# A change to a kernel

A Trainium2 kernel in Tile for eight cores. Each change is traced through the code before it is run; then its result is given, and at the end why.

## The reference

~~~python
import jax, jax.numpy as jnp
from jax import lax
import numpy as np
D_MODEL = 1024
BATCH = 1
SEQ = 256
DEPTH = 2
HEAD_DIM = 64
N_ATTN_HEADS = 8
N_SGU_GROUPS = 8
ATTN_WIDTH = N_ATTN_HEADS * HEAD_DIM
SGU_WIDTH = N_SGU_GROUPS * HEAD_DIM
MIX_WIDTH = ATTN_WIDTH + SGU_WIDTH
IN_COLS = 3 * ATTN_WIDTH + N_ATTN_HEADS + 2 * SGU_WIDTH
Q_BLOCK = 128
CHUNK = 128
D_FF_DENSE = 2816
N_EXPERTS = 8
TOP_K = 2
D_FF_EXPERT = 3584
N_MOD = 6
EPS = 1e-6
N_DENSE = (DEPTH + 1) // 2
N_MOE = DEPTH // 2
kernel_name = "hybrid_fox_sgu_moe_block"
def rmsnorm(x, g):
    xf = x.astype(jnp.float32)
    y = xf * lax.rsqrt(jnp.mean(xf * xf, axis=-1, keepdims=True) + EPS)
    return (y * g.astype(jnp.float32)).astype(x.dtype)
def layernorm_nobias(x, g):
    xf = x.astype(jnp.float32)
    xc = xf - jnp.mean(xf, axis=-1, keepdims=True)
    y = xc * lax.rsqrt(jnp.mean(xc * xc, axis=-1, keepdims=True) + EPS)
    return (y * g.astype(jnp.float32)).astype(x.dtype)
def forgetting_attention(q, k, v, log_f):
    B, H, S, dh = q.shape
    nb = S // Q_BLOCK
    scale = HEAD_DIM ** -0.5
    L = jnp.cumsum(log_f, axis=-1)
    qb = q.reshape(B, H, nb, Q_BLOCK, dh).transpose(2, 0, 1, 3, 4)
    Lb = L.reshape(B, H, nb, Q_BLOCK).transpose(2, 0, 1, 3)
    k_pos = jnp.arange(S)
    def one_block(args):
        q_blk, L_blk, i = args
        q_pos = i * Q_BLOCK + jnp.arange(Q_BLOCK)
        logits = jnp.einsum('bhqd,bhkd->bhqk', q_blk, k).astype(jnp.float32) * scale
        logits = logits + L_blk[..., :, None] - L[..., None, :]
        logits = jnp.where(k_pos[None, :] <= q_pos[:, None], logits, -jnp.inf)
        p = jax.nn.softmax(logits, axis=-1).astype(v.dtype)
        return jnp.einsum('bhqk,bhkd->bhqd', p, v)
    out = lax.map(one_block, (qb, Lb, jnp.arange(nb)))
    return out.transpose(1, 2, 0, 3, 4).reshape(B, H, S, dh)
def spatial_gating(u, v, w_spatial, b_spatial):
    B, S, _ = u.shape
    nc = S // CHUNK
    causal = jnp.tril(jnp.ones((CHUNK, CHUNK), dtype=w_spatial.dtype))
    w = w_spatial * causal[None]
    vc = v.reshape(B, nc, CHUNK, N_SGU_GROUPS, HEAD_DIM)
    mixed = jnp.einsum('gts,bcsgd->bctgd', w, vc) + b_spatial.T[:, :, None]
    out = u.reshape(B, nc, CHUNK, N_SGU_GROUPS, HEAD_DIM) * mixed
    return out.reshape(B, S, SGU_WIDTH)
def token_mixer(h, w_in, b_forget, g_v, w_spatial, b_spatial, g_out_attn, g_out_sgu, w_out):
    B, S, _ = h.shape
    z = jnp.einsum('bsd,dc->bsc', h, w_in)
    o1 = ATTN_WIDTH
    o2 = 2 * ATTN_WIDTH
    o3 = 3 * ATTN_WIDTH
    o4 = o3 + N_ATTN_HEADS
    def heads(t):
        return t.reshape(B, S, N_ATTN_HEADS, HEAD_DIM).transpose(0, 2, 1, 3)
    q = heads(z[..., :o1])
    k = heads(z[..., o1:o2])
    v = heads(z[..., o2:o3])
    log_f = jax.nn.log_sigmoid(z[..., o3:o4].astype(jnp.float32)
                               + b_forget.astype(jnp.float32)).transpose(0, 2, 1)
    attn = forgetting_attention(q, k, v, log_f)
    attn = attn.transpose(0, 2, 1, 3).reshape(B, S, ATTN_WIDTH)
    uv = jax.nn.gelu(z[..., o4:])
    u = uv[..., :SGU_WIDTH]
    sv = layernorm_nobias(uv[..., SGU_WIDTH:], g_v)
    sgu = spatial_gating(u, sv, w_spatial, b_spatial)
    merged = jnp.concatenate([rmsnorm(attn, g_out_attn), rmsnorm(sgu, g_out_sgu)], axis=-1)
    return jnp.einsum('bsm,md->bsd', merged, w_out)
def swiglu(h, w_gate_up, w_down, d_ff):
    gu = jnp.einsum('...d,df->...f', h, w_gate_up)
    act = jax.nn.silu(gu[..., :d_ff]) * gu[..., d_ff:]
    return jnp.einsum('...f,fd->...d', act, w_down)
def moe_swiglu(h, w_router, w_gate_up_exp, w_down_exp):
    B, S, D = h.shape
    xt = h.reshape(B * S, D)
    logits = jnp.einsum('nd,de->ne', xt, w_router).astype(jnp.float32)
    top_vals, top_idx = lax.top_k(logits, TOP_K)
    top_w = jax.nn.softmax(top_vals, axis=-1)
    gates = jnp.sum(jax.nn.one_hot(top_idx, N_EXPERTS, dtype=jnp.float32) * top_w[..., None], axis=1)
    gates = gates.astype(h.dtype)
    out = jnp.zeros_like(xt)
    for e in range(N_EXPERTS):
        out = out + gates[:, e:e + 1] * swiglu(xt, w_gate_up_exp[e], w_down_exp[e], D_FF_EXPERT)
    return out.reshape(B, S, D)
def setup_float32(seed: int = 0) -> dict:
    key = jax.random.key(0)
    ks = jax.random.split(key, 24)
    f32 = jnp.float32
    D = D_MODEL
    def nrm(k, shape, scale):
        return jax.random.normal(k, shape, f32) * scale
    def gain(k, shape):
        return 1.0 + 0.02 * jax.random.normal(k, shape, f32)
    return {
        "x": jax.random.normal(ks[0], (BATCH, SEQ, D), f32),
        "c": jax.random.normal(ks[1], (BATCH, D), f32),
        "w_ada": nrm(ks[2], (DEPTH, D, N_MOD * D), 0.1 * D ** -0.5),
        "b_ada": nrm(ks[3], (DEPTH, N_MOD * D), 0.01),
        "g_pre_mix": gain(ks[4], (DEPTH, D)),
        "g_post_mix": gain(ks[5], (DEPTH, D)),
        "g_pre_ffn": gain(ks[6], (DEPTH, D)),
        "g_post_ffn": gain(ks[7], (DEPTH, D)),
        "w_in": nrm(ks[8], (DEPTH, D, IN_COLS), D ** -0.5),
        "b_forget": jax.random.uniform(ks[9], (DEPTH, N_ATTN_HEADS), f32, 1.0, 5.0),
        "g_v": gain(ks[10], (DEPTH, SGU_WIDTH)),
        "w_spatial": nrm(ks[11], (DEPTH, N_SGU_GROUPS, CHUNK, CHUNK), 0.5 * CHUNK ** -0.5),
        "b_spatial": 1.0 + nrm(ks[12], (DEPTH, N_SGU_GROUPS, CHUNK), 0.1),
        "g_out_attn": gain(ks[13], (DEPTH, ATTN_WIDTH)),
        "g_out_sgu": gain(ks[14], (DEPTH, SGU_WIDTH)),
        "w_out": nrm(ks[15], (DEPTH, MIX_WIDTH, D), MIX_WIDTH ** -0.5),
        "w_gate_up_dense": nrm(ks[16], (N_DENSE, D, 2 * D_FF_DENSE), D ** -0.5),
        "w_down_dense": nrm(ks[17], (N_DENSE, D_FF_DENSE, D), D_FF_DENSE ** -0.5),
        "w_router": nrm(ks[18], (N_MOE, D, N_EXPERTS), D ** -0.5),
        "w_gate_up_exp": nrm(ks[19], (N_MOE, N_EXPERTS, D, 2 * D_FF_EXPERT), D ** -0.5),
        "w_down_exp": nrm(ks[20], (N_MOE, N_EXPERTS, D_FF_EXPERT, D), D_FF_EXPERT ** -0.5),
    }
def reference_float32(x, c, w_ada, b_ada, g_pre_mix, g_post_mix, g_pre_ffn, g_post_ffn,
              w_in, b_forget, g_v, w_spatial, b_spatial, g_out_attn, g_out_sgu, w_out,
              w_gate_up_dense, w_down_dense, w_router, w_gate_up_exp, w_down_exp):
    c_act = jax.nn.silu(c)
    for l in range(DEPTH):
        mod = jnp.einsum('bd,dm->bm', c_act, w_ada[l]) + b_ada[l]
        sh_m, sc_m, gt_m, sh_f, sc_f, gt_f = [m[:, None, :] for m in jnp.split(mod, N_MOD, axis=-1)]
        h = rmsnorm(x, g_pre_mix[l]) * (1.0 + sc_m) + sh_m
        y = token_mixer(h, w_in[l], b_forget[l], g_v[l], w_spatial[l], b_spatial[l],
                        g_out_attn[l], g_out_sgu[l], w_out[l])
        x = x + (1.0 + gt_m) * rmsnorm(y, g_post_mix[l])
        h = rmsnorm(x, g_pre_ffn[l]) * (1.0 + sc_f) + sh_f
        if l % 2 == 0:
            y = swiglu(h, w_gate_up_dense[l // 2], w_down_dense[l // 2], D_FF_DENSE)
        else:
            y = moe_swiglu(h, w_router[l // 2], w_gate_up_exp[l // 2], w_down_exp[l // 2])
        x = x + (1.0 + gt_f) * rmsnorm(y, g_post_ffn[l])
    return x
_drawn_inputs = setup_float32
def setup_float32(seed=0):
    import zlib
    import numpy as np
    out = dict(_drawn_inputs(seed))
    spreads = {}
    factors = {'g_v': 2.96}
    for name, (base, spread) in spreads.items():
        noise = np.random.default_rng([zlib.crc32(name.encode()), seed]).standard_normal(out[name].shape)
        drawn = base * np.exp(spread * noise) if base else spread * noise
        out[name] = __import__('jax').numpy.asarray(drawn.astype(out[name].dtype))
    for name, factor in factors.items():
        out[name] = (out[name] * factor).astype(out[name].dtype)
    return out
def setup_inputs():
    return {k: jnp.asarray(v).astype(jnp.bfloat16) for k, v in setup_float32(0).items()}
def reference(**inputs):
    out = reference_float32(**{k: v.astype(jnp.float32) for k, v in inputs.items()})
    return jax.tree.map(lambda v: v.astype(jnp.bfloat16), out)
~~~

## The kernel

This version passes the check below. Parts that the changes do not touch are left out, as marked.

~~~python
from contextlib import ExitStack
from concourse import mybir, bass
from concourse.masks import make_identity
A = ("core_a", "core_b", "hbm")
BF = mybir.dt.bfloat16
F16 = mybir.dt.float16
F32 = mybir.dt.float32
U32 = mybir.dt.uint32
ACT = mybir.ActivationFunctionType
OP = mybir.AluOpType
AX = mybir.AxisListType
EPS = 1e-6
RG = [list(range(8))]
LNEXP = "natural_log_exp_and_others"
GELU = "gelu_apprx_tanh_and_others"
SILU = "silu_and_others"
GC = 0.044715
GS = 2 * 0.7978845608028654
def input_shard_spec():
    return {
        "b_forget": (None, A),
        "g_v": (None, A),
        "w_spatial": (None, A, None, None),
        "b_spatial": (None, A, None),
        "g_out_attn": (None, A),
        "g_out_sgu": (None, A),
        "w_down_dense": (None, A, None),
        "w_gate_up_exp": (None, "core_a", None, None),
        "w_down_exp": (None, "core_a", ("core_b", "hbm"), None),
    }
def kernel(tc, ins, outs):
    nc = tc.nc
    out = outs[0]
    pid = nc.sync.partition_id()
# ... lines 35 to 43 left out
    ):
# ... lines 45 to 48 left out
        def psum(shape, dt=F32):
            if front_open:
                return pp.tile(shape, dt, name="ps", tag="ps")
            return psx(shape, dt)
        epst = cp.tile([128, 1], F32, name="epst")
        nc.vector.memset(epst[:], EPS)
        def table(name):
            nc.scalar.preload_act_table_set(name)
        def rsqrt(dst, src, scale):
            nc.scalar.activation(dst, src, ACT.Ln, scale=scale, bias=epst[:])
            nc.scalar.activation(dst, dst, ACT.Exp, scale=-0.5)
        queue = []
        def enqueue(dst, srcv):
            queue.append((dst, srcv))
        def release(n, after=None):
            for _ in range(n):
                if not queue:
                    return
                dst, srcv = queue.pop(0)
                if callable(dst):
                    dst = dst()
                d = nc.sync.dma_start(out=dst, in_=srcv)
                if after is not None:
                    tc.add_manual_dep(d.ins, after.ins.name,
                                      mybir.DependencyInfo(mybir.DependencyClass.Sync, mybir.DependencyReason.DATA))
        def warm(n, after=None):
            for i in range(n):
                mm = nc.tensor.matmul(wps[:], lhsT=wrm[:, 0:128], rhs=wrm[:], start=True, stop=True)
                if i == 0 and after is not None:
                    tc.add_manual_dep(mm.ins, after.ins.name,
                                      mybir.DependencyInfo(mybir.DependencyClass.Sync, mybir.DependencyReason.DATA))
        cstk = wk.tile([8, 128], BF, name="cstk", tag="dq0")
        nc.sync.dma_start(out=cstk[:], in_=ins["c"].rearrange("o (k p) -> (o k) p", p=128))
        xnat = wk.tile([128, 2, 1024], BF, name="xnat", tag="xnat")
        nc.sync.dma_start(out=xnat[:], in_=ins["x"][0].rearrange("(b p) d -> p b d", p=128))
        adasrc = [ins["w_ada"][l].rearrange("(k p) f -> p k f", p=128) for l in range(2)]
        wa0a = wk.tile([128, 8, 256], BF, name="wa0a", tag="ed1")
        nc.sync.dma_start(out=wa0a[:], in_=adasrc[0][:, :, bass.ds(pid * 256, 256)])
        stka = wk.tile([18, 128], BF, name="stka", tag="dq1")
        stk = cp.tile([96, 128], BF, name="stk")
        stkb = wk.tile([10, 128], BF, name="stkb", tag="G1")
        PTb = cp.tile([128, 10], F32, name="PTb")
        def b_ada(dst, l, o, st):
            nc.sync.dma_start(out=dst, in_=ins["b_ada"][l][bass.ds(pid * st + o, st)].rearrange("(k p) -> k p", p=128))
        b_ada(stka[0:2, :], 0, 0, 256)
        nc.sync.dma_start(out=stka[2:18, :], in_=ins["g_pre_mix"].rearrange("l (k p) -> (l k) p", p=128))
        def mixer_w(l):
            wn = wk.tile([128, 8, 132], BF, name=f"wn{l}", tag="wn")
            wt = wk.tile([128, 8, 192], BF, name=f"wt{l}", tag="wt")
            wo = wk.tile([128, 1024], BF, name=f"wo{l}", tag="wo")
            s = ins["w_in"][l].rearrange("(k p) f -> p k f", p=128)
            enqueue(wn[:, :, 64:128], s[:, :, bass.ds(pid * 64 + 2056, 64)])
            enqueue(wn[:, :, 128:129], s[:, :, bass.ds(pid + 1536, 1)])
            for dst, o in ((wt[:, :, 0:64], 0), (wt[:, :, 64:128], 1544), (wt[:, :, 128:192], 512), (wn[:, :, 0:64], 1024)):
                enqueue(dst, s[:, :, bass.ds(pid * 64 + o, 64)])
            enqueue(wo[64:128, :], ins["w_out"][l][bass.ds(pid * 64 + 512, 64), :])
            enqueue(wo[0:64, :], ins["w_out"][l][bass.ds(pid * 64, 64), :])
            return wn, wt, wo
        mw = [mixer_w(0), None]
        release(3)
        bfg = cp.tile([128, 2], BF, name="bfg")
        nc.sync.dma_start(out=bfg[:], in_=ins["b_forget"].rearrange("l o -> (l o)").partition_broadcast(128))
        wsp = cp.tile([128, 2, 128], BF, name="wsp")
        nc.sync.dma_start(out=wsp[:], in_=ins["w_spatial"].rearrange("l g t s -> t (l g) s"))
        bsb = cp.tile([128, 2, 128], BF, name="bsb")
        xo_nat = wk.tile([32, 1024], BF, name="xo_nat", tag="xo_nat")
        small = [(stk[16 * i:16 * i + 16, :], ins[g].rearrange("l (k p) -> (l k) p", p=128))
                 for i, g in enumerate(["g_post_mix", "g_pre_ffn", "g_post_ffn"])]
        small += [(stk[48:50, 0:64], ins["g_out_attn"][:, :]), (stk[48:50, 64:128], ins["g_out_sgu"][:, :]),
                  (stk[50:52, 0:64], ins["g_v"][:, :]), (stk[50:52, 64:128], ins["g_v"][:, :]),
                  (bsb[:], ins["b_spatial"].rearrange("l g t -> (l g) t").partition_broadcast(128)),
                  (xo_nat[:], ins["x"][0][bass.ds(pid * 32, 32), :])]
        small += [(stkb[o:o + n, :], ins["b_ada"][l][bass.ds(pid * n * 128 + c, n * 128)].rearrange("(k p) -> k p", p=128))
                  for l, o, n, c in ((0, 0, 4, 2048), (1, 4, 6, 0))]
        wa0b = wk.tile([128, 8, 512], BF, name="wa0b", tag="eg0")
        for h in range(2):
            enqueue(wa0b[:, 4 * h:4 * h + 4, :], adasrc[0][:, 4 * h:4 * h + 4, bass.ds(pid * 512 + 2048, 512)])
        wdg = [wk.tile([128, 8, 352], BF, name=f"wdg{w}", tag=("eg1", "ed2")[w]) for w in range(2)]
        gsrc = ins["w_gate_up_dense"][0].rearrange("(k p) f -> p k f", p=128)
        for w in range(2):
            enqueue(wdg[w][:], gsrc[:, :, bass.ds(pid * 352 + 2816 * w, 352)])
        wdd = wk.tile([128, 3, 1024], BF, name="wdd", tag="oh")
        dsrc = ins["w_down_dense"][0]
        enqueue(wdd[:, 0:2, :], dsrc[0:256, :].rearrange("(c p) d -> p c d", p=128))
        enqueue(wdd[0:96, 2, :], dsrc[256:352, :])
        wa1 = wk.tile([128, 8, 768], BF, name="wa1", tag="eg2")
        for h in range(4):
            enqueue(wa1[:, 2 * h:2 * h + 2, :], adasrc[1][:, 2 * h:2 * h + 2, bass.ds(pid * 768, 768)])
        mw[1] = mixer_w(1)
        wr_b = cp.tile([128, 8, 8], BF, name="wr_b")
        enqueue(wr_b[:], ins["w_router"][0].rearrange("(k p) e -> p k e", p=128))
        FG = ((0, 2), (2, 2), (4, 3))
        ew = {}
        def expert_loads(e, pool):
            s1 = ins["w_gate_up_exp"][0][e].rearrange("(k p) f -> p k f", p=128)
            s2 = ins["w_down_exp"][0][e].rearrange("(c p) d -> p c d", p=128)
            def tiles(g, cn):
                def f():
                    if (e, g) not in ew:
                        ew[e, g] = (pool.tile([128, 8, 2, cn * 128], BF, name=f"eg{g}", tag=f"eg{g}"),
                                    pool.tile([128, cn, 1024], BF, name=f"ed{g}", tag=f"ed{g}"))
                    return ew[e, g]
                return f
# ... lines 152 to 162 left out
        wrm = cp.tile([128, 512], BF, name="wrm")
        nc.vector.memset(wrm[:], 0.0)
        wps = pw.tile([128, 512], F32, name="wps")
        id32 = cp.tile([128, 128], F32, name="id32")
        make_identity(nc, id32[:])
        idb = cp.tile([128, 128], BF, name="idb")
        nc.vector.tensor_copy(idb[:], id32[:])
        idh = cp.tile([128, 128], F16, name="idh")
        nc.vector.tensor_copy(idh[:], id32[:])
        onesb = cp.tile([128, 128], BF, name="onesb")
        nc.vector.memset(onesb[:], 1.0)
        ones64 = cp.tile([128, 128], BF, name="ones64")
        nc.vector.memset(ones64[:], 1.0 / 64)
        onesh = cp.tile([128, 128], F16, name="onesh")
# ... lines 177 to 180 left out
        csil = cp.tile([128, 8], F32, name="csil")
# ... lines 182 to 184 left out
        chl = cp.tile([128, 8, 2], F16, name="chl")
        nc.vector.tensor_copy(chl[:, :, 0], csil[:])
        nc.vector.tensor_tensor(chl[:, :, 1], csil[:], chl[:, :, 0], op=OP.subtract)
        uo = wk.tile([128, 256], F32, name="uo", tag="t1")
# ... lines 189 to 191 left out
        uoh = cp.tile([128, 256], F16, name="uoh")
        nc.vector.tensor_copy(uoh[:], uo[:])
        cb32 = wk.tile([128, 256], F32, name="cb32", tag="hfa")
# ... lines 195 to 197 left out
        cbb = cp.tile([128, 256], BF, name="cbb")
        nc.vector.tensor_copy(cbb[:], cb32[:])
        iot = wk.tile([128, 256], F32, name="iot", tag="t2")
        nc.gpsimd.iota(iot[:], pattern=[[1, 256]], base=1, channel_multiplier=0, allow_small_or_imprecise_dtypes=True)
        ioth = cp.tile([128, 256], F16, name="ioth")
        nc.vector.tensor_copy(ioth[:], iot[:])
        sv = cp.tile([128, 2, 128], F16, name="sv")
        nc.gpsimd.memset(sv[:, :, 0:64], 0.0)
        shf = cp.tile([32, 224], F16, name="shf")
        nc.vector.memset(shf[:], 0.0)
        nc.vector.tensor_copy(shf[:, 96:128], id32[0:32, 0:32])
        qtab = cp.tile([128, 4], F32, name="qtab")
# ... lines 210 to 212 left out
        qf = cp.tile([128, 2], F32, name="qf")
        ss = wk.tile([128, 2], F32, name="ss")
        xsq = wk.tile([128, 2, 1024], BF, name="xsq", tag="hT")
# ... lines 216 to 218 left out
        xr = wk.tile([128, 2], F32, name="xr")
        rsqrt(xr[:], ss[:], 1.0 / 1024)
        def mod_part(name, w, n, bias, cc, i, ma):
            pm = psum([128, n, 2])
            for j in range(n):
                for k in range(8):
                    nc.tensor.matmul(pm[:, j, :], lhsT=w[:, k, j * 128:(j + 1) * 128], rhs=chl[:, k, :],
                                     start=(k == 0), stop=(k == 7))
            mm = cp.tile([128, n], F32, name=f"mm{name}")
            nc.vector.tensor_reduce(mm[:], pm[:], axis=AX.X, op=OP.add)
            fin = nc.vector.tensor_tensor(mm[:], mm[:], bias() if callable(bias) else bias, op=OP.add)
            inc = cc.remote_dma_broadcast_einops(ma[:], mm[:], remote_sem=cc.sems[i], repeat="R p j -> S p R j")
            return inc, fin
        def phase(*tiles):
            return tc.collective(replica_groups=RG, shared_outs=[t[:] for t in tiles], sems=len(tiles))
        def mixer_tiles():
            return [wk.tile([128, 8, 4], F32, name="stg", tag="stg")] + [
                wk.tile([128, 8, 288], F16, name=f"rc{i}", tag=f"rc{'AS'[i]}") for i in range(2)]
        def affine(name, g, sc):
            t = cp.tile([128, 8], F32, name=name)
            nc.vector.scalar_tensor_tensor(t[:], sc, 1.0, g, op0=OP.add, op1=OP.mult)
            return t[:]
        PTa = cp.tile([128, 18], F32, name="PTa")
        def first_bias():
            pTa = psum([128, 18], BF)
            nc.tensor.transpose(pTa[:], stka[:], idb[0:18, 0:18])
            nc.vector.tensor_copy(PTa[:], pTa[:])
            return PTa[:, 0:2]
        X = cp.tile([128, 8, 32], F32, name="X")
        PT = cp.tile([128, 52], F32, name="PT")
        wspT = [cp.tile([128, 128], BF, name=f"wspT{l}") for l in range(2)]
        bfg32 = cp.tile([128, 2], F32, name="bfg32")
        def late_setup():
            pws = psum([128, 2, 128], BF)
            for l in range(2):
                nc.tensor.transpose(pws[:, l, :], wsp[:, l, :], idb[:])
            nc.vector.tensor_scalar(bfg32[:], bfg[:], -1.0, None, op0=OP.mult)
            def dve():
                for l in range(2):
                    nc.vector.tensor_tensor(wspT[l][:], pws[:, l, :], uoh[:, 0:128], op=OP.mult)
            return dve
        def late_params():
            pT = psum([128, 52], BF)
            nc.tensor.transpose(pT[:], stk[0:52, :], idb[0:52, 0:52])
            nc.vector.tensor_copy(PT[:], pT[:])
        def own_tokens():
            px = psum([128, 8, 32], BF)
            for k in range(8):
                nc.tensor.transpose(px[:, k, :], xo_nat[:, k * 128:(k + 1) * 128], idb[0:32, 0:32])
            nc.vector.tensor_copy(X[:], px[:])
        def gain(which, l):
            return PT[:, 16 * which + 8 * l:16 * which + 8 * l + 8]
        def bc_t(v):
            return v.unsqueeze(2).broadcast_to([128, 8, 32])
        def bc_k(v):
            return v.unsqueeze(1).broadcast_to([128, 8, 32])
        def v8(ap):
            return ap.rearrange("p (k t) -> p k t", k=8)
        def vtk(ap):
            return ap.rearrange("p (t k) -> p k t", k=8)
        def rstd(src, tag, nwarm, mid):
            sq = wk.tile([128, 8, 32], BF, name="sq", tag="sq")
            nc.scalar.activation(sq[:], src, ACT.Square)
            mid()
            pr = psum([128, 32])
            for k in range(8):
                nc.tensor.matmul(pr[:], lhsT=onesb[:], rhs=sq[:, k, :], start=(k == 0), stop=(k == 7))
            warm(nwarm)
            r = wk.tile([128, 32], F32, name="rs", tag=tag)
            rsqrt(r[:], pr[:], 1.0 / 1024)
            return bc_k(r[:])
        def post(y, G, nwarm=5):
            t1 = wk.tile([128, 8, 32], F32, name="t1", tag="t1")
            rb = rstd(y, "rpost", nwarm, lambda: nc.vector.tensor_tensor(t1[:], y, bc_t(G), op=OP.mult))
            nc.vector.tensor_tensor(t1[:], t1[:], rb, op=OP.mult)
            nc.vector.tensor_tensor(X[:], X[:], t1[:], op=OP.add)
        def pre(A_, B_, dst, nwarm=12):
            t2 = wk.tile([128, 8, 32], F32, name="t2", tag="t2")
            rb = rstd(X[:], "rpre", nwarm, lambda: nc.vector.tensor_tensor(t2[:], X[:], bc_t(A_), op=OP.mult))
            nc.vector.tensor_tensor(t2[:], t2[:], rb, op=OP.mult)
            return nc.vector.tensor_tensor(dst, t2[:], bc_t(B_), op=OP.add)
        def send_h(cc, i, hT, hs):
            inc = cc.remote_dma_broadcast_einops(hT[:], hs[:], remote_sem=cc.sems[i], repeat="R p e -> S p R e")
            cc.wait_inc(cc.sems[i], inc, acquire=[hT[:]])
            return hT[:].rearrange("p r (t k) -> p k (r t)", k=8)
        def h_tile():
            return wk.tile([128, 8, 256], F16, name="hT", tag="hT")
        def reduce_sum(rc):
            py = psum([128, 256])
            for r in range(8):
                nc.tensor.matmul(py[:], lhsT=idh[:], rhs=rc[:, r, 0:256], start=(r == 0), stop=(r == 7))
            return py
        def evac(k, part, po):
            dst = part[:, :, k * 32:(k + 1) * 32]
            srcv = po[:].rearrange("p (s t) -> p s t", s=8)
            if k in (0, 2, 4, 5, 7):
                return nc.scalar.copy(dst, srcv)
            return nc.vector.tensor_copy(dst, srcv)
        def mixer(l, h, rel, first, between, mid, cc, i0, stg, rcs):
# ... lines 318 to 331 left out
            svn = wk.tile([128, 2, 64], F32, name="svn", tag="svn")
            st = wk.tile([128, 4], F32, name="st", tag="st")
            scr = wk.tile([128, 64], F32, name="scr", tag="scr")
# ... lines 335 to 341 left out
            fx = wk.tile([128, 2], F32, name="fx", tag="fx")
            for b in range(2):
                nc.vector.tensor_scalar(fx[:, b:b + 1], zb[b][:, 64:65], -1.0, bfg32[:, l:l + 1], op0=OP.mult, op1=OP.add)
            fa = wk.tile([128, 2], F32, name="fa", tag="fa")
            nc.vector.scalar_tensor_tensor(fa[:], fx[:], -1.0, fx[:], op0=OP.mult, op1=OP.min)
            table(LNEXP)
            uu = wk.tile([128, 256], F32, name="uu", tag="uT")
            ua = wk.tile([128, 256], F32, name="ua", tag="y1")
# ... lines 350 to 355 left out
            stf = wk.tile([128, 4], F32, name="stf", tag="stf")
            nl = wk.tile([128, 2], F32, name="nl", tag="nl")
            nlh = wk.tile([128, 2], F16, name="nlh", tag="nlh")
            nll = wk.tile([128, 2], F16, name="nll", tag="nll")
            mean = wk.tile([128, 2], F32, name="mean", tag="mean")
            var = wk.tile([128, 2], F32, name="var", tag="var")
# ... lines 362 to 368 left out
            qT = wk.tile([64, 256], F16, name="qT", tag="qT")
            nc.vector.tensor_scalar(qT[:], pqu[Lo, :], 0.125, None, op0=OP.mult)
            nc.vector.tensor_scalar(var[:], var[:], 0.0, None, op0=OP.max)
            kT = wk.tile([64, 256], F16, name="kT", tag="kT")
# ... lines 373 to 399 left out
            if l == 0:
                late_params()
            nc.scalar.activation(ua[Hi, :], ua[Hi, :], ACT.Exp, scale=-GS * GC)
            nc.scalar.activation(ua[Hi, :], ua[Hi, :], ACT.Ln, bias=1.0)
            nc.scalar.activation(ua[Hi, :], ua[Hi, :], ACT.Exp, scale=-1.0)
            nc.gpsimd.tensor_tensor(uu[Hi, :], uu[Hi, :], ua[Hi, :], op=OP.mult)
            ms = wk.tile([128, 2, 128], F32, name="ms", tag="ms")
            msf = ms[:].rearrange("p b t -> p (b t)")
            P, rs, mx = [], [], []
            for b in range(2):
                n = 128 * (b + 1)
                mx.append(wk.tile([128, 1], F32, name="mx", tag=f"mx{b}"))
                nc.vector.tensor_reduce(mx[b][:], pS[b][:, 0:n], axis=AX.X, op=OP.max, negate=True)
                P.append(wk.tile([128, 256], F16, name="P", tag=f"P{b}"))
                rs.append(wk.tile([128, 1], F32, name="rsum", tag=f"rsum{b}"))
                nc.scalar.activation(P[b][:, 0:n], pS[b][:, 0:n], ACT.Exp, bias=mx[b][:], accum_out=rs[b][:])
            nc.vector.scalar_tensor_tensor(ms[Hi], pM[Hi], PT[Hi, 50 + l:51 + l], bsb[Hi, l:l + 1, :].broadcast_to([64, 2, 128]),
                                           op0=OP.mult, op1=OP.add)
            v = wk.tile([128, 2, 64], F16, name="v", tag="v")
            nc.vector.tensor_copy(v[:], pv[:])
            mT = wk.tile([128, 256], F16, name="mT", tag="mT")
            sqm = wk.tile([128, 256], BF, name="sqm", tag="sqm")
            pO = psum([64, 256])
            PTs = []
            def weights(b):
                nc.vector.reciprocal(rs[b][:], rs[b][:])
                dq = wk.tile([128, 128], F16, name="dq", tag=f"dq{b}")
                nc.vector.tensor_scalar(dq[:], idh[:], rs[b][:], None, op0=OP.mult)
                pPT = psum([128, 256])
                for c in range(b + 1):
                    nc.tensor.matmul(pPT[:, c * 128:(c + 1) * 128], lhsT=P[b][:, c * 128:(c + 1) * 128], rhs=dq[:],
                                     start=True, stop=True)
                t = wk.tile([128, 256], F16, name="PTs", tag=f"PTs{b}")
                nc.scalar.copy(t[:, 0:(b + 1) * 128], pPT[:, 0:(b + 1) * 128])
                PTs.append(t)
            weights(0)
            nc.vector.tensor_tensor(msf[Hi, :], msf[Hi, :], uu[Hi, :], op=OP.mult)
            nc.vector.tensor_scalar(mT[Hi, :], msf[Hi, :], PT[Hi, 48 + l:49 + l], None, op0=OP.mult)
            weights(1)
            for b in range(2):
                for c in range(b + 1):
                    nc.tensor.matmul(pO[:, b * 128:(b + 1) * 128], lhsT=v[:, c, :], rhs=PTs[b][:, c * 128:(c + 1) * 128],
                                     start=(c == 0), stop=(c == b))
            nc.scalar.activation(sqm[Hi, :], msf[Hi, :], ACT.Square)
            nc.vector.tensor_scalar(mT[Lo, :], pO[:], PT[Lo, 48 + l:49 + l], None, op0=OP.mult)
            nc.scalar.activation(sqm[Lo, :], pO[:], ACT.Square)
            parts = [wk.tile([128, 8, 288], F16, name=f"part{i}", tag=f"part{i}") for i in range(2)]
            incs = []
            for i, R in enumerate((Hi, Lo)):
                for k in range(8):
                    po = psum([128, 256])
                    nc.tensor.matmul(po[:], lhsT=wo[R, k * 128:(k + 1) * 128], rhs=mT[R, :], start=True, stop=True)
                    evac(k, parts[i], po)
                po = psum([128, 256])
                nc.tensor.matmul(po[:], lhsT=ones64[R, :], rhs=sqm[R, :], start=True, stop=True)
                fin = nc.vector.tensor_copy(parts[i][:, :, 256:288].bitcast(BF), po[:].rearrange("p (s t) -> p s t", s=8))
                incs.append(cc.remote_dma_broadcast_einops(rcs[i][:], parts[i][:], remote_sem=cc.sems[i0 + 1 + i],
                                                           rearrange="R p S e -> S p R e"))
            extra = between(fin)
            for i in range(2):
                cc.wait_inc(cc.sems[i0 + 1 + i], incs[i], acquire=[rcs[i][:]])
# ... lines 461 to 463 left out
            for i in range(2):
                pst = psum([128, 32])
                for r in range(8):
                    nc.tensor.matmul(pst[:], lhsT=idb[:], rhs=rcs[i][:, r, 256:288].bitcast(BF), start=(r == 0), stop=(r == 7))
                py = reduce_sum(rcs[i])
                rr = wk.tile([128, 32], F32, name="rr", tag=f"rr{i}")
                rsqrt(rr[:], pst[:], 1.0 / 8)
                y = wk.tile([128, 8, 32], F32, name="y", tag=f"y{i}")
# ... lines 472 to 479 left out
        ma = cp.tile([128, 8, 2], F32, name="ma0a")
        mb = cp.tile([128, 8, 4], F32, name="ma0b")
        mt = mixer_tiles()
        with phase(ma, *mt, mb) as cc:
            inc, fin = mod_part("0a", wa0a, 2, first_bias, cc, 0, ma)
            cc.wait_inc(cc.sems[0], inc, acquire=[ma[:]])
            ma = ma[:].rearrange("p r j -> p (r j)")
            for _ in range(6):
                release(1, fin)
                queue.insert(0, small.pop(0))
                release(1, fin)
            for i, sm in enumerate(small):
                queue.insert(2 * i + 1, sm)
            dg = wk.tile([128, 2, 2, 128], F16, name="dg", tag="part0")
# ... lines 494 to 499 left out
            h0 = wk.tile([128, 8, 256], F16, name="h0", tag="hk")
            A0 = affine("A0", PTa[:, 2:10], ma[:, 8:16])
            for k in range(8):
                pk = psum([128, 256])
                for b in range(2):
                    for w in range(2):
                        nc.tensor.matmul(pk[:, b * 128:(b + 1) * 128], lhsT=xnat[:, b, k * 128:(k + 1) * 128],
                                         rhs=dg[:, b, w, :], start=(w == 0), stop=(w == 1))
                if k % 2 == 0:
                    nc.vector.tensor_scalar(h0[:, k, :], pk[:], A0[:, k:k + 1], ma[:, k:k + 1], op0=OP.mult, op1=OP.add)
                else:
                    nc.scalar.activation(h0[:, k, :], pk[:], ACT.Identity, scale=A0[:, k:k + 1], bias=ma[:, k:k + 1])
            def between0(fin):
                pTb = psum([128, 10], BF)
                nc.tensor.transpose(pTb[:], stkb[:], idb[0:10, 0:10])
                nc.vector.tensor_copy(PTb[:], pTb[:])
                inc, f2 = mod_part("0b", wa0b, 4, PTb[:, 0:4], cc, 4, mb)
                release(12, f2)
                own_tokens()
                nc.vector.tensor_copy(qf[:], qtab[:, bass.ds(vquad * 2, 2)])
                warm(4)
                return lambda: cc.wait_inc(cc.sems[4], inc, acquire=[mb[:]])
            mbf = mb[:].rearrange("p r j -> p (r j)")
            def mid0():
                mods["G0"] = affine("G0", gain(0, 0), mbf[:, 0:8])
                mods["Af0"] = affine("Af0", gain(1, 0), mbf[:, 16:24])
                mods["Gf0"] = affine("Gf0", gain(2, 0), mbf[:, 24:32])
            y = mixer(0, h0, (10,), late_setup, between0, mid0, cc, 1, *mt[:1], mt[1:])
# ... lines 528 to 530 left out
        hs = wk.tile([128, 256], F16, name="hs", tag="hs")
        fin = pre(Af0, mb[:, 8:16], vtk(hs[:]))
        hT = h_tile()
        rc = wk.tile([128, 8, 256], F16, name="rc", tag="rcA")
        m1 = cp.tile([128, 8, 6], F32, name="ma1")
        with phase(hT, rc, m1) as cc:
            hT = send_h(cc, 0, hT, hs)
            release(7, fin)
            table(SILU)
            fa_ = wk.tile([128, 4, 256], F16, name="fact", tag="fact")
            CN = (128, 128, 96)
            for c, cn in enumerate(CN):
                pgu = psum([128, 2, 256])
                for w in range(2):
                    for k in range(8):
                        nc.tensor.matmul(pgu[0:cn, w, :], lhsT=wdg[w][:, k, c * 128:c * 128 + cn],
                                         rhs=hT[:, k, :], start=(k == 0), stop=(k == 7))
                sg = wk.tile([128, 256], F32, name="sg", tag="sg", bufs=2)
                nc.scalar.activation(sg[0:cn, :], pgu[0:cn, 0, :], ACT.Silu)
                nc.vector.tensor_tensor(fa_[0:cn, c, :], sg[0:cn, :], pgu[0:cn, 1, :], op=OP.mult)
            part = wk.tile([128, 8, 256], F16, name="part", tag="part0")
            def down(po, k, c):
                nc.tensor.matmul(po[:], lhsT=wdd[0:CN[c], c, k * 128:(k + 1) * 128], rhs=fa_[0:CN[c], c, :],
                                 start=(c == 0), stop=(c == 2))
# ... lines 555 to 572 left out
        py = reduce_sum(rc)
# ... lines 574 to 578 left out
        hs = wk.tile([128, 256], F16, name="hs", tag="hs")
        fin = pre(A1, m1[:, 0:8], vtk(hs[:]))
        table(GELU)
        hT1 = h_tile()
        mt = mixer_tiles()
        def between1(fin):
            release(4, fin)
            warm(5)
# ... lines 587 to 591 left out
        wr = cp.tile([128, 8, 8], F32, name="wr")
        nc.gpsimd.tensor_copy(wr[:], wr_b[:])
        hf = wk.tile([128, 8, 32], F32, name="hfa", tag="hfa")
        fin = pre(Af1, m1[:, 24:32], hf[:], 4)
        hs = wk.tile([128, 256], F16, name="hs", tag="hs")
# ... lines 597 to 602 left out
        gtg = wk.tile([32, 8, 8], F16, name="gtg")
        ccm = phase(hTg, gtg)
        cc = ccm.__enter__()
        inc = cc.remote_dma_broadcast_einops(hTg[:], hs[:], remote_sem=cc.sems[0], repeat="R p e -> S p R e")
        lg = wk.tile([32, 8], F32, name="lg")
        nc.vector.tensor_copy(lg[:], pl[:])
        tv = wk.tile([32, 8], F32, name="tv")
        ti = wk.tile([32, 8], U32, name="ti")
        nc.vector.max_with_indices(tv[:], ti[:], lg[:])
        gw = wk.tile([32, 2], F32, name="gw")
# ... lines 613 to 615 left out
        tif = wk.tile([32, 8], F32, name="tif")
        nc.vector.tensor_scalar(tif[:], ti[:], 1.0, None, op0=OP.add)
        ga = wk.tile([32, 2, 8], F32, name="ga")
# ... lines 619 to 623 left out
        gt = wk.tile([32, 8], F16, name="gt")
        fin = nc.vector.tensor_scalar(gt[:], ga[:, 0, :], gw[:, 0:1], None, op0=OP.mult)
        inc1 = cc.remote_dma_broadcast_einops(gtg[:], gt[:], remote_sem=cc.sems[1], repeat="R p e -> S p R e")
        release(99, fin)
        cc.wait_inc(cc.sems[0], inc, acquire=[hTg[:]])
        cc.wait_inc(cc.sems[1], inc1, acquire=[gtg[:]])
# ... lines 630 to 635 left out
        pgus = [ps_u.tile([128, 2, 256], F32, name=f"pgu{i}") for i in range(2)]
        acc = [ps_u.tile([128, 512], F32, name=f"acc{i}") for i in range(4)]
        clear = [*pgus, acc[0], acc[1]]
        def dummy(n):
            for i in range(n):
                t = clear.pop(0)[:]
                nc.tensor.matmul(t if len(t.shape) == 2 else t.rearrange("p w n -> p (w n)"), lhsT=wrm[:, 0:128], rhs=wrm[:],
                                 start=True, stop=True)
        def psx(shape, dt=F32):
            return ps_x.tile(shape, dt, name="px", tag="px")
        hnat = wk.tile([128, 2, 1024], F16, name="hnat", tag="xnat")
# ... lines 647 to 659 left out
        g0 = wk.tile([128, 2, 4], F32, name="g0")
        nc.vector.tensor_scalar(g0[:], pg[:, :, 0:4], qf[:, 0:1], None, op0=OP.mult)
        gq = wk.tile([128, 2, 4], F32, name="gq")
        nc.vector.scalar_tensor_tensor(gq[:], pg[:, :, 4:8], qf[:, 1:2], g0[:], op0=OP.mult, op1=OP.add)
        mkh = wk.tile([128, 2, 4], F16, name="mkh")
# ... lines 665 to 673 left out
        cnti = wk.tile([1, 4], I32, name="cnti")
        sl = wk.tile([128, 2, 4], F32, name="sl")
# ... lines 676 to 678 left out
        og = wk.tile([128, 2, 4, 256], F16, name="og", tag="hT")
        def one_hot(e):
            ohs[e] = wk.tile([128, 2, 256], BF, name="oh", tag=("uT", "y1")[e % 2])
            for b in range(2):
                nc.vector.tensor_scalar(ohs[e][:, b, :], ioth[:], sl[:, b, e:e + 1], None, op0=OP.is_equal)
# ... lines 684 to 688 left out
        yT = wk.tile([128, 8, 256], F16, name="yT", tag="oh")
        nc.gpsimd.memset(yT[:], 0.0)
        y2 = wk.tile([128, 2, 1024], F16, name="ye2", tag="hk")
        yev = [[wk.tile([128, 1024], F16, name=f"ye{e}{w}", tag=t)[:] for w, t in enumerate(tags)]
# ... lines 693 to 698 left out
        def setreg(eng, i, v):
            r = eng.shape_register(i)
            eng.move_shape([r], [[(1, v)]])
            return r
        def width(reg, e, eng):
            nval[eng, e] = eng.value_load(cnti[0:1, e:e + 1], min_val=1, max_val=256)
            reg[e] = setreg(eng, e, nval[eng, e])
        def over(reg, e, eng, full, i):
            reg[e] = setreg(eng, i + e, eng.snap((nval[eng, e] - 1) // 128) * (full - 1) + 1)
        xe = {}
        def gather(e, q):
            if q == 0:
                xe[e] = wk.tile([128, 8, 256], BF, name=f"xe{e}", tag=("part1", "rcS")[e % 2])
# ... lines 712 to 724 left out
        G = [wk.tile([128, 4, 256], (F16, BF)[w], name=f"G{w}", tag=("fact", "G1")[w]) for w in range(2)]
        def scatter_table(e):
            pG = psx([128, 2, 2, 128], F16)
            for w in range(2):
                for b in range(2):
                    nc.tensor.transpose(pG[:, w, b, :], og[:, b, e, w * 128:(w + 1) * 128], idh[:])
            for w in range(2):
                nc.vector.tensor_copy(G[w][:, e].rearrange("p (b t) -> p b t", b=2), pG[:, w])
        parts = [wk.tile([128, 8, 256], F16, name=f"part{i}", tag=f"part{i}") for i in range(1)]
        def scatter(es, part, ks):
            for k in ks:
                po = psx([128, 256])
                K = slice(k * 128, (k + 1) * 128)
                for e in es:
                    nc.tensor.matmul(po[:], lhsT=yev[e][0][:, K], rhs=G[0][:, e, :], start=(e == es[0]), stop=(e == es[-1]))
                for e in es:
                    nc.tensor.matmul(po[:].shape_from_register(wsc[e]), lhsT=yev[e][1][:, K],
                                     rhs=G[1][:, e, :].shape_from_register(wsc[e]), start=False, stop=True,
                                     skip_group_check=True)
                evac(k, part, po)
# ... lines 745 to 750 left out
        def accum(k):
            return acc[k // 2][:, (k % 2) * 256:(k % 2 + 1) * 256]
        def outputs_t(e):
            for k in range(8):
                if k % 4 < 2:
                    nc.vector.tensor_copy(yT[:, k, :].shape_from_register(wdve[e]), accum(k).shape_from_register(wdve[e]))
                else:
                    nc.scalar.activation(yT[:, k, :].shape_from_register(wact[e]), accum(k).shape_from_register(wact[e]), ACT.Copy)
# ... lines 759 to 774 left out
        for e in range(4):
            pend = []
            def flush():
                c, ac, t2, cl = pend.pop(0)
                for k in range(8):
                    nc.tensor.matmul(accum(k).shape_from_register(wtok[e]), lhsT=t2[:, cl, k * 128:(k + 1) * 128],
                                     rhs=ac[:].shape_from_register(wtok[e]), start=(c == 0 and k % 2 == 0), stop=(c == 6),
                                     skip_group_check=True)
            for g, (c0, cn) in enumerate(FG):
                t1, t2 = ew[e, g]
                for cl in range(cn):
# ... lines 786 to 791 left out
                    sg = wk.tile([128, 256], F32, name="sg", tag="sg", bufs=2)
                    nc.scalar.activation(sg[:], pgu[:, 0, :], ACT.Silu)
                    ac = wk.tile([128, 256], BF, name="ac", tag="ac", bufs=3)
# ... lines 795 to 809 left out
                    elif 1 <= c < 5:
                        scatter((0, 1, 2), parts[0], (2 * c - 2, 2 * c - 1))
                        if c == 4:
                            rcs = [wk.tile([128, 8, 256], F16, name=f"rc{i}", tag=("rcA", "xnat")[i]) for i in range(2)]
# ... lines 814 to 821 left out
        parts.append(wk.tile([128, 8, 256], F16, name="part1", tag="part1"))
# ... lines 823 to 825 left out
        cc.wait_inc(cc.sems[0], inc, acquire=[rcs[0][:]])
        py = psx([128, 256])
# ... lines 828 to 832 left out
        xts = wk.tile([32, 1024], F32, name="xts", tag="oh")
# ... lines 834 to 837 left out
        cc.wait_inc(cc.sems[1], inc1, acquire=[rcs[1][:]])
# ... lines 839 to 841 left out
        sq = wk.tile([128, 8, 32], BF, name="sq", tag="sq")
        nc.scalar.activation(sq[:], v8(py[:]), ACT.Square)
        yg = wk.tile([128, 8, 32], F16, name="yg", tag="t2")
# ... lines 845 to 851 left out
        rt = wk.tile([32, 1], F32, name="rt")
        nc.scalar.activation(rt[:], pr[:], ACT.Ln, scale=1.0 / 1024, bias=epst[0:32, :])
        nc.scalar.activation(rt[:], rt[:], ACT.Exp, scale=-0.5)
        on = wk.tile([32, 1024], BF, name="on", tag="G1")
        oa = [wk.tile([32, 8, 512], BF, name=f"oa{i}", tag=("hT", "eg0")[i]) for i in range(2)]
# ... lines 857 to 869 left out
~~~

## The check

Each version is built for the chip and then run in the instruction-level simulator with its race detector on. The run must end, and the outputs must be finite and agree with the reference within bounds. A version can fail by a data race, a semaphore race, a deadlock, NaN or inf, wrong values, a read of memory that it has not written, or a refusal by the build. The simulator fills memory that was never written with NaN and refuses most reads of bytes that still belong to an earlier tile. Tile gives a tile its slot at its first write; tiles of one tag take their slots in the order in which the code first writes them, while other ready work may be reordered; a deadlock over slots is found when the kernel is built.

## Change 1, to the kernel above

~~~diff
--- before.py
+++ after.py
@@ -85,7 +85,8 @@
         wa0a = wk.tile([128, 8, 256], BF, name="wa0a", tag="ed1")
         nc.sync.dma_start(out=wa0a[:], in_=adasrc[0][:, :, bass.ds(pid * 256, 256)])
         stka = wk.tile([18, 128], BF, name="stka", tag="dq1")
-        stk = cp.tile([96, 128], BF, name="stk")
+        stk = cp.tile([48, 128], BF, name="stk")
+        stkc = wk.tile([4, 128], BF, name="stkc", tag="lg")
         stkb = wk.tile([10, 128], BF, name="stkb", tag="G1")
         PTb = cp.tile([128, 10], F32, name="PTb")
         def b_ada(dst, l, o, st):
@@ -114,10 +115,10 @@
         xo_nat = wk.tile([32, 1024], BF, name="xo_nat", tag="xo_nat")
         small = [(stk[16 * i:16 * i + 16, :], ins[g].rearrange("l (k p) -> (l k) p", p=128))
                  for i, g in enumerate(["g_post_mix", "g_pre_ffn", "g_post_ffn"])]
-        small += [(stk[48:50, 0:64], ins["g_out_attn"][:, :]), (stk[48:50, 64:128], ins["g_out_sgu"][:, :]),
-                  (stk[50:52, 0:64], ins["g_v"][:, :]), (stk[50:52, 64:128], ins["g_v"][:, :]),
-                  (bsb[:], ins["b_spatial"].rearrange("l g t -> (l g) t").partition_broadcast(128)),
-                  (xo_nat[:], ins["x"][0][bass.ds(pid * 32, 32), :])]
+        small = [(bsb[:], ins["b_spatial"].rearrange("l g t -> (l g) t").partition_broadcast(128)),
+                 (stkc[0:2, 0:64], ins["g_out_attn"][:, :]), (stkc[0:2, 64:128], ins["g_out_sgu"][:, :]),
+                 (stkc[2:4, :].rearrange("l (i d) -> l i d", i=2), ins["g_v"][:, :].unsqueeze(1).broadcast_to([2, 2, 64]))] + small
+        small += [(xo_nat[:], ins["x"][0][bass.ds(pid * 32, 32), :])]
         small += [(stkb[o:o + n, :], ins["b_ada"][l][bass.ds(pid * n * 128 + c, n * 128)].rearrange("(k p) -> k p", p=128))
                   for l, o, n, c in ((0, 0, 4, 2048), (1, 4, 6, 0))]
         wa0b = wk.tile([128, 8, 512], BF, name="wa0b", tag="eg0")
@@ -245,7 +246,8 @@
             nc.vector.tensor_copy(PTa[:], pTa[:])
             return PTa[:, 0:2]
         X = cp.tile([128, 8, 32], F32, name="X")
-        PT = cp.tile([128, 52], F32, name="PT")
+        PTc = cp.tile([128, 4], F32, name="PTc")
+        PT = cp.tile([128, 48], F32, name="PT")
         wspT = [cp.tile([128, 128], BF, name=f"wspT{l}") for l in range(2)]
         bfg32 = cp.tile([128, 2], F32, name="bfg32")
         def late_setup():
@@ -258,8 +260,12 @@
                     nc.vector.tensor_tensor(wspT[l][:], pws[:, l, :], uoh[:, 0:128], op=OP.mult)
             return dve
         def late_params():
-            pT = psum([128, 52], BF)
-            nc.tensor.transpose(pT[:], stk[0:52, :], idb[0:52, 0:52])
+            pT = psum([128, 4], BF)
+            nc.tensor.transpose(pT[:], stkc[:], idb[0:4, 0:4])
+            nc.vector.tensor_copy(PTc[:], pT[:])
+        def late_gains():
+            pT = psum([128, 48], BF)
+            nc.tensor.transpose(pT[:], stk[:], idb[0:48, 0:48])
             nc.vector.tensor_copy(PT[:], pT[:])
         def own_tokens():
             px = psum([128, 8, 32], BF)
@@ -413,7 +419,7 @@
                 P.append(wk.tile([128, 256], F16, name="P", tag=f"P{b}"))
                 rs.append(wk.tile([128, 1], F32, name="rsum", tag=f"rsum{b}"))
                 nc.scalar.activation(P[b][:, 0:n], pS[b][:, 0:n], ACT.Exp, bias=mx[b][:], accum_out=rs[b][:])
-            nc.vector.scalar_tensor_tensor(ms[Hi], pM[Hi], PT[Hi, 50 + l:51 + l], bsb[Hi, l:l + 1, :].broadcast_to([64, 2, 128]),
+            nc.vector.scalar_tensor_tensor(ms[Hi], pM[Hi], PTc[Hi, 2 + l:3 + l], bsb[Hi, l:l + 1, :].broadcast_to([64, 2, 128]),
                                            op0=OP.mult, op1=OP.add)
             v = wk.tile([128, 2, 64], F16, name="v", tag="v")
             nc.vector.tensor_copy(v[:], pv[:])
@@ -434,14 +440,14 @@
                 PTs.append(t)
             weights(0)
             nc.vector.tensor_tensor(msf[Hi, :], msf[Hi, :], uu[Hi, :], op=OP.mult)
-            nc.vector.tensor_scalar(mT[Hi, :], msf[Hi, :], PT[Hi, 48 + l:49 + l], None, op0=OP.mult)
+            nc.vector.tensor_scalar(mT[Hi, :], msf[Hi, :], PTc[Hi, l:l + 1], None, op0=OP.mult)
             weights(1)
             for b in range(2):
                 for c in range(b + 1):
                     nc.tensor.matmul(pO[:, b * 128:(b + 1) * 128], lhsT=v[:, c, :], rhs=PTs[b][:, c * 128:(c + 1) * 128],
                                      start=(c == 0), stop=(c == b))
             nc.scalar.activation(sqm[Hi, :], msf[Hi, :], ACT.Square)
-            nc.vector.tensor_scalar(mT[Lo, :], pO[:], PT[Lo, 48 + l:49 + l], None, op0=OP.mult)
+            nc.vector.tensor_scalar(mT[Lo, :], pO[:], PTc[Lo, l:l + 1], None, op0=OP.mult)
             nc.scalar.activation(sqm[Lo, :], pO[:], ACT.Square)
             parts = [wk.tile([128, 8, 288], F16, name=f"part{i}", tag=f"part{i}") for i in range(2)]
             incs = []
@@ -484,10 +490,11 @@
             inc, fin = mod_part("0a", wa0a, 2, first_bias, cc, 0, ma)
             cc.wait_inc(cc.sems[0], inc, acquire=[ma[:]])
             ma = ma[:].rearrange("p r j -> p (r j)")
-            for _ in range(6):
+            for _ in range(4):
                 release(1, fin)
                 queue.insert(0, small.pop(0))
                 release(1, fin)
+            release(2, fin)
             for i, sm in enumerate(small):
                 queue.insert(2 * i + 1, sm)
             dg = wk.tile([128, 2, 2, 128], F16, name="dg", tag="part0")
@@ -510,6 +517,7 @@
                 else:
                     nc.scalar.activation(h0[:, k, :], pk[:], ACT.Identity, scale=A0[:, k:k + 1], bias=ma[:, k:k + 1])
             def between0(fin):
+                late_gains()
                 pTb = psum([128, 10], BF)
                 nc.tensor.transpose(pTb[:], stkb[:], idb[0:10, 0:10])
                 nc.vector.tensor_copy(PTb[:], pTb[:])
~~~

### Trace

1. The hunks in diff order.
 - `stk` shrinks from 96 to 48 rows. A new `stkc` [4,128] BF is added in `wk` with tag "lg".
 - The `small` list is rebuilt and reordered. `bsb` and three `stkc` DMAs come first, then the three `stk` gain DMAs, `xo_nat`, and two `stkb` DMAs. The two `g_v` DMAs become one broadcast DMA.
 - `PT` goes from 52 to 48 columns and `PTc` [128,4] F32 is added in `cp`.
 - `late_params` now transposes `stkc` into `PTc`. A new `late_gains` transposes `stk` into `PT`.
 - Three readers in `mixer` move from `PT[.., 48..51]` to `PTc[.., 0..3]`.
 - The release loop goes from 6 trips to 4, followed by `release(2, fin)`.
 - `between0` calls `late_gains()` first.

2. Tag "lg". The other holder shown is `lg = wk.tile([32, 8], F32, name="lg")`, whose default tag is its name. Could the two collide? `stkc` is first written by DMA at the start and last read by the transpose in `late_params` under `if l == 0`. `lg` is first written by `nc.vector.tensor_copy(lg[:], pl[:])` in the router, far later. The slot grows from 32 to 256 bytes at most. The order of first writes equals code order, so no cycle arises.

3. Contents of `PTc`. Rows 0:2 of `stkc` hold `g_out_attn` in columns 0:64 and `g_out_sgu` in 64:128. After the transpose, `PTc[Lo, l]` is the attention gain and `PTc[Hi, l]` the SGU gain. Rows 2:4 hold `g_v` twice, so `PTc[Hi, 2+l]` is `g_v[l]`. Formerly these were columns 48+l and 50+l; the values match. The DMA destination view `l i d` keeps partitions in dim 0 and steps only inside the row. Its source is [2,2,64] with a repeat. The Trainium skill's DMA page lets a source repeat and forbids only a destination element named more than once, so this DMA is legal.

4. New transposes. `late_params` uses `stkc[:]` with `idb[0:4, 0:4]` into [128,4] BF, and `late_gains` uses `stk[:]` with `idb[0:48, 0:48]` into [128,48] BF. Both counts are even, so the two-slot pairing of 2-byte transposes into PSUM words leaves every element in place. The tiles come from `psum`, tag "ps", and are evacuated by a VectorE copy at once. `gain(2, 0)` reads columns 32:40 and `gain(2, 1)` columns 40:48, inside 48. `mid0` reads `PT` and is handed to `mixer` separately from `between0`; its call is among the left-out lines, while `extra = between(fin)` is printed. The names fit a `mid` after `between`.

5. Queue at the release loop. `mixer_w(0)` enqueues 2 + 4 + 2 = 8 and `release(3)` leaves 5. Then come wa0b ×2, wdg ×2, wdd ×2, wa1 ×4, mixer_w(1) ×8 and wr_b. The expert enqueues (partly left out) come later.
 - Old `small` has 3 + 6 + 2 = 11 entries. The new one has 4 + 3 + 1 + 2 = 10.
 - Old loop, 6 trips: each trip pops one queue entry and one small. Out go five mixer weights, wa0b half 0, and 6 smalls. Five smalls remain: second g_v, bsb, xo_nat, stkb0, stkb1.
 - New loop, 4 trips: trip 1 pops a weight and bsb; trips 2 to 4 pop a weight and one `stkc` DMA each. Then `release(2, fin)` pops the fifth mixer weight and wa0b half 0. The same 6 queue entries leave, but only 4 smalls. Six smalls remain: stk0, stk1, stk2, xo_nat, stkb0, stkb1.

6. The interleave `queue.insert(2 * i + 1, sm)`.
 - Old queue: 0 wa0b h1, 1 g_v second, 2 wdg0, 3 bsb, 4 wdg1, 5 xo_nat, 6 wdd a, 7 stkb0, 8 wdd b, 9 stkb1, 10 wa1…
 - New queue: 0 wa0b h1, 1 stk0, 2 wdg0, 3 stk1, 4 wdg1, 5 stk2, 6 wdd a, 7 xo_nat, 8 wdd b, 9 stkb0, 10 wa1 part 0, 11 stkb1, 12 wa1 part 1…
 The last small moves from index 9 to index 11.

7. How many entries are released before `between0` reads? The call is `mixer(0, h0, (10,), late_setup, between0, ...)`, whose `rel` is (10,). The `release` inside `mixer` is among the left-out lines. The count is consistent in the old code: ten entries end exactly at stkb1, and the following `release(12, f2)` takes wa1 ×4 plus mixer_w(1) ×8 = 12 exactly. So 10 is the amount issued before `between0`. The diff leaves `(10,)` unchanged, and no other printed line releases between the loop and `between0`.

8. Does ten cover the new needs? Indices 0 to 9 go out, so stk0..2, xo_nat and stkb0 are issued. `late_gains` and `own_tokens` therefore have their bytes. Index 11, the DMA into `stkb[4:10, :]` from `b_ada[1]`, is still queued.

9. The read: in `between0`, `nc.tensor.transpose(pTb[:], stkb[:], idb[0:10, 0:10])` takes all ten rows, then `nc.vector.tensor_copy(PTb[:], pTb[:])`. Only afterwards does `release(12, f2)` pop wa1 part 0 and stkb1. Could Tile order the DMA before the transpose? The DMA is traced after the read, so the dependency drawn is write-after-read and the DMA waits for the transpose. Rows 4:10 of `stkb` have no writer before this read. `stkb` is the first printed holder of tag "G1", so those bytes were never written and hold the simulator's NaN.

10. Consequence if it runs on. A TensorE transpose is a matmul against an identity, so NaN rows reach at least `PTb[:, 4:10]`. Those six columns match the six-column layer-1 modulation bias, and with 0 × NaN the layer-0 bias `PTb[:, 0:4]` may be hit too. Either way `m1` is poisoned on every schedule.

11. Remaining places. `release(12, f2)` now leaves one mixer_w(1) entry (`wo[0:64]`) for `release(7, fin)` in the FFN phase; that is still traced before the layer-1 mixer reads it. `bsb` is issued earlier than before, ahead of its reader. Space: `PT` + `PTc` total the same 208 bytes, and `stk` keeps 256 bytes per partition. No semaphore changes.

12. Weighing. The layout move to `PTc`/`stkc` is sound. The release arithmetic is not: six smalls remain with a fixed release of ten, so the sixth is issued only after the code has read its destination. This is certain on every schedule, provided the left-out release is the ten passed in. The first thing met is a read of never-written `stkb` rows; NaN downstream is its result. The forecast is a failure by an unwritten read.

Verdict before the run: it reads memory that it has not written, or goes out of bounds (chance of passing: 5 in 100).

### Result

The version produced NaN or inf.

~~~text
concourse.bass_interp.WorkerFailure: Worker process crashed during simulation: 1 (exit code 1), 2 (exit code 1), 3 (exit code 1), 4 (exit code 1), 5 (exit code 1), 6 (exit code 1), 7 (exit code 1), 8 (exit code 1)
Worker 1 raised bass_rust.NonfiniteError: ps_565 has 768 nan elements, 60%
(The other workers' errors are in this exception's `raised`, and on stderr.)
~~~

## Trying a fix

Steps 6 to 9 found it: `ps_565` is `pTb`, [128, 10], and 768 of 1280 elements are columns 4:10, the six unwritten `stkb` rows. A repair must issue one more small before the interleave, so the unchanged `(10,)` and `release(12, f2)` fit again.

~~~diff
--- before.py
+++ after.py
@@ -491,9 +491,9 @@
             cc.wait_inc(cc.sems[0], inc, acquire=[ma[:]])
             ma = ma[:].rearrange("p r j -> p (r j)")
-            for _ in range(4):
+            for _ in range(5):
                 release(1, fin)
                 queue.insert(0, small.pop(0))
                 release(1, fin)
-            release(2, fin)
+            release(1, fin)
             for i, sm in enumerate(small):
                 queue.insert(2 * i + 1, sm)
~~~

Five trips issue five mixer weights, `bsb`, three `stkc` loads and the first `stk` load; `release(1, fin)` issues the first `wa0b` half. Five smalls remain at indices 1 to 9, so ten entries end at `stkb[4:10, :]` and the next twelve end with `mixer_w(1)`. The total is 11 + 10 + 12 = 33, with no new tile or space. The left-out use of `rel` and a hidden fault around `stkc` or `late_gains` are the remaining risks, both small. Chance of passing: 90 in 100.

The patched version passed the check.

The pass confirms that the fault is gone and that no second one shows; the patched version was not run on a chip. The patch cures it by issuing the sixth leftover small earlier. It gives up a little of the new order: the `g_post_mix` load now goes ahead of `wa0b` half 0. "A repair must issue one more small before the interleave" is too strong: a denser interleave with every small within index 9 would serve too.

## Why change 1 failed

A load must be traced before its reader. Tile takes dependencies from code order, so a DMA that `release(12, f2)` issues after the transpose waits behind that read instead of feeding it. The order of the loads comes from the code, and the message fits it: four columns of the PSUM tile are finite and six are not. Before the change, six smalls left in the loop and five stayed, and that kept the last load inside the ten.

On a chip (not run) the code shows harm too: the transpose would take whatever bytes lay there, and the layer-1 bias would not reach `PTb` in time.

The trace in hindsight. Steps 5 to 9 found the fault, and their counts recompute. Step 12 and the verdict are false in the kind of failure, "a failure by an unwritten read": the unwritten rows were read, but that read was not refused; the report is NaN elements in a PSUM tile. Step 10's guess that "the layer-0 bias `PTb[:, 0:4]` may be hit too" is settled: 60% is six columns of ten, so four stayed finite. Step 7 rested on a left-out `release`; the message and the pass with `(10,)` unchanged bear it out. Step 11's leftover `wo[0:64]` load is gone from the patched version, where 11 + 10 + 12 = 33 entries run through that load.

To carry over. When a change alters the number or order of entries in a release queue with fixed counts, recompute the index of every load and compare it with the count issued before its reader, to the last entry.
